# A change to a kernel

A Trainium2 kernel in raw Bass. Each change is traced through the code before it is run; then its result is given, and at the end why.

## The inputs

From the reference program:

~~~python
D_MODEL = 1024
BATCH = 1
SEQ = 512
DEPTH = 2
SB_HEADS = 8
SB_HEAD_DIM = 64
SB_WIDTH = SB_HEADS * SB_HEAD_DIM
DIFF_HEADS = 4
DIFF_QK_DIM = 64
DIFF_V_DIM = 2 * DIFF_QK_DIM
DIFF_QK_WIDTH = DIFF_HEADS * 2 * DIFF_QK_DIM
DIFF_V_WIDTH = DIFF_HEADS * DIFF_V_DIM
ROPE_THETA = 500000.0
ROT_DIM = DIFF_QK_DIM // 4
Q_BLOCK = 128
IN_COLS = 3 * SB_WIDTH + 2 * DIFF_QK_WIDTH + DIFF_V_WIDTH + 2 * D_MODEL
PEER_HEADS = 8
PEER_N_KEYS = 128
PEER_N_EXPERTS = PEER_N_KEYS * PEER_N_KEYS
PEER_TOPK = 16
PEER_QUERY_DIM = 256
PEER_HALF_DIM = PEER_QUERY_DIM // 2
PEER_CHUNK = 128
NORM_EPS = 1e-6
kernel_name = "hybrid_sb_diffattn_peer_adaln"
_drawn_inputs = setup_inputs
def setup_inputs(seed: int = 0) -> dict:
    key = jax.random.key(seed)
    ks = jax.random.split(key, 20)
    f32 = jnp.float32
    D = D_MODEL
    nrm = lambda k, shape, s: jax.random.normal(k, shape, f32) * s
    return {
        "x": nrm(ks[0], (BATCH, SEQ, D), 1.0),
        "c": nrm(ks[1], (BATCH, D), 1.0),
        "norm1_g": 1.0 + nrm(ks[2], (DEPTH, D), 0.02),
        "norm2_g": 1.0 + nrm(ks[3], (DEPTH, D), 0.02),
        "ada_w": nrm(ks[4], (DEPTH, D, 6 * D), 0.5 * D ** -0.5),
        "ada_b": nrm(ks[5], (DEPTH, 6 * D), 0.02),
        "w_in": nrm(ks[6], (DEPTH, D, IN_COLS), D ** -0.5),
        "gate_b": nrm(ks[7], (DEPTH, 2 * D), 0.02),
        "diff_lambda": nrm(ks[8], (DEPTH, 4, DIFF_QK_DIM), 0.1),
        "diff_subln_g": 1.0 + nrm(ks[9], (DEPTH, DIFF_V_DIM), 0.02),
        "w_branch_sb": nrm(ks[10], (DEPTH, SB_WIDTH, D), SB_WIDTH ** -0.5),
        "w_branch_diff": nrm(ks[11], (DEPTH, DIFF_V_WIDTH, D), DIFF_V_WIDTH ** -0.5),
        "w_out": nrm(ks[12], (DEPTH, D, D), D ** -0.5),
        "peer_wq": nrm(ks[13], (DEPTH, D, PEER_HEADS * PEER_QUERY_DIM), D ** -0.5),
        "peer_subkeys": nrm(ks[14], (DEPTH, PEER_HEADS, 2, PEER_N_KEYS, PEER_HALF_DIM), PEER_HALF_DIM ** -0.5),
        "peer_u": nrm(ks[15], (DEPTH, PEER_N_EXPERTS, D), D ** -0.5),
        "peer_v": nrm(ks[16], (DEPTH, PEER_N_EXPERTS, D), 1.0),
        "final_g": 1.0 + nrm(ks[17], (D,), 0.02),
    }
def setup_inputs(seed=0):
    import zlib
    import numpy as np
    out = dict(_drawn_inputs(seed))
    spreads = {}
    factors = {'gate_b': 4.031, 'diff_subln_g': 3.279, 'final_g': 2.872}
    for name, (base, spread) in spreads.items():
        noise = np.random.default_rng([zlib.crc32(name.encode()), seed]).standard_normal(out[name].shape)
        drawn = base * np.exp(spread * noise) if base else spread * noise
        out[name] = __import__('jax').numpy.asarray(drawn.astype(out[name].dtype))
    for name, factor in factors.items():
        out[name] = (out[name] * factor).astype(out[name].dtype)
    return out
~~~

## The kernel

This version passes the check below. Parts that the changes do not touch are left out, as marked.

~~~python
import math
from contextlib import ExitStack
import numpy as np
import concourse.bass as bass
from concourse import mybir
F32 = mybir.dt.float32
U32 = mybir.dt.uint32
ALU = mybir.AluOpType
ACT = mybir.ActivationFunctionType
AX = mybir.AxisListType
P = 128
D = 1024
KD = D // P
SEQ = 512
CH = SEQ // P
# ... lines 16 to 18 left out
MT = D // P
N_KEYS = 128
N_EXPERTS = N_KEYS * N_KEYS
HEADS = 8
TOPK = 16
# ... lines 24 to 30 left out
GATE1, SHIFT2, GAIN2, GATE2, SHIFT1, GAIN1 = range(6)
RING = 8
V_PE = 8
LOWEST = -3.0e38
LAM_INIT = [0.8 - 0.6 * math.exp(-0.3 * i) for i in range(DEPTH)]
IDENT, NEG_UPPER, NEG_ONES, STRICT, NEG_MASK, ROPE_PERM = range(6)
# ... lines 37 to 58 left out
A_RING = 0
# ... lines 60 to 62 left out
A_PEER_SUM = 24832
# ... lines 64 to 68 left out
def build(nc, io, out):
    with ExitStack() as ctx:
        def sb(name, shape, dt=F32):
            return ctx.enter_context(nc.sbuf_tensor(name, shape, dt))
        def sem(name):
            return ctx.enter_context(nc.semaphore(name))
        ps = ctx.enter_context(nc.psum_tensor("ps", [P, 8, 512], F32))
        x = sb("x_res", [P, CH, D])
        hT = sb("hT", [P, KD, SEQ])
        mod = sb("mod", [P, 6, D])
        g_row = sb("g_row", [P, D])
        h_row = sb("h_row", [P, D])
        const = sb("const", [P, N_CONST, P])
        ones = sb("ones", [P, P])
        cos_t = sb("cos_t", [P, SEQ])
        sin_t = sb("sin_t", [P, SEQ])
        c_raw = sb("c_raw", [P, KD])
        c_sig = sb("c_sig", [P, KD])
        c_act = sb("c_act", [P, KD])
        lam_sum = sb("lam_sum", [P, 2])
        lam_exp = sb("lam_exp", [P, 2])
        lam_init = sb("lam_init", [P, DEPTH])
        lam_rest = sb("lam_rest", [P, DEPTH])
        neg_lam = sb("neg_lam", [P, 1])
        g_sub = sb("g_sub", [P, P])
        gate_b = sb("gate_b", [P, 2 * MT])
        ss = sb("ss", [P, CH])
        root0 = sb("root0", [P, CH])
        rstd = sb("rstd", [P, CH])
        newton = sb("newton", [P, 2, CH])
        eps = sb("eps", [P, 1])
        nmax = sb("nmax", [P, 8])
        zsum = sb("zsum", [P, 8])
        rz = sb("rz", [P, 8])
        yss = sb("yss", [P, CH])
        yroot0 = sb("yroot0", [P, CH])
        yr = sb("yr", [P, CH])
        arena = sb("arena", [P, ARENA])
# ... lines 107 to 122 left out
        L = part(A_L, 2, CH, SEQ)
# ... lines 124 to 141 left out
        ring_u = part(A_RING, RING, D)
        ring_v = part(A_RING + RING * D, RING, D)
        scores = part(A_SCORES, CH, 2, N_KEYS)
        peer_sum = part(A_PEER_SUM, CH, D)
        h2 = part(A_H2, CH, D)
        at = [A_TOPK]
        def small(*dims):
            v = part(at[0], *dims)
            at[0] += int(np.prod(dims))
            assert at[0] <= A_SCORES
            return v
        sc_work = small(2, N_KEYS)
        cand = small(TOPK, TOPK)
        cand_work = small(TOPK, TOPK)
# ... lines 156 to 168 stand in the diff
        diag = small(V_PE, P)
# ... lines 170 to 178 stand in the diff
            "c_in const_in x_in c_sig_done c_act_done zeros_done layer_done small_in lam_summed lam_exped g_in "
            "norm_gain bias_in mod_mm mod_evac acc_done sq_done sq2_done norm_h tr_done hT_ev "
            "q_ev k_ev v_ev dqraw_ev dkraw_ev dv_mm dv_ev rope_mm dq_ready dk_ready "
# ... lines 182 to 189 stand in the diff
        proj = [sem(f"proj{i}") for i in range(6)]
        m_in = [sem(f"m_in{i}") for i in range(2)]
        m_mm = [sem(f"m_mm{i}") for i in range(2)]
        q_in = [sem(f"q_in{i}") for i in range(2)]
        u_in = [sem(f"u_in{i}") for i in range(RING)]
        v_in = [sem(f"v_in{i}") for i in range(RING)]
        def C(n):
            return const[:, n, :]
# ... lines 198 to 201 left out
        def _(sp):
            def park():
                sp.sem_inc(S["parked_sp"], 1)
# ... lines 205 to 211 left out
            def load_half(half, slot):
                sp.dma_start(ada_w[slot], io["ada_w"][bass.ds(half, 1)]
# ... lines 214 to 223 left out
            def load_g(l, which):
                sp.wait_ge(S["norm_gain"], l * 2 + which + 1)
                park()
                sp.dma_start(g_row[:, :], io["norm_g"][bass.ds(l * 2 + which, 1), :]
                             .partition_broadcast(P).rearrange("p a d -> p (a d)")).then_inc(S["g_in"], 16)
            with sp.Fori(0, DEPTH) as l:
                sp.wait_ge(S["layer_done"], l + 1)
                park()
                sp.dma_start(lam_raw[:, :, :], io["lam"][bass.ds(l, 1)].partition_broadcast(P)
                             .rearrange("p a b c -> p (a b) c")).then_inc(S["small_in"], 16)
                sp.dma_start(g_sub[:, :], io["g_sub"][bass.ds(l, 1), :].partition_broadcast(P)
                             .rearrange("p a d -> p (a d)")).then_inc(S["small_in"], 16)
                sp.dma_start(gate_b[:, :], io["gate_b"][bass.ds(l, 1)]
# ... lines 237 to 239 left out
                park()
                with sp.Fori(0, TURNS) as t:
                    i = l * TURNS + t
                    n0 = FIRST_BLOCKS + TURN_BLOCKS * i
                    def load_turn_half(b):
                        half = 2 * n0 + b
                        sp.wait_ge(S["acc_done"], half - 2)
                        park()
                        load_half(half, (2 * FIRST_BLOCKS + b) % 3)
                    def load_w(g):
                        sp.wait_ge(proj[g], i + 1)
                        park()
                        sp.dma_start(w_qkv[:, g], io["w_qkv"][bass.ds(i * 6 + g, 1)]
# ... lines 253 to 256 left out
                    sp.dma_start(bias0[0:1, :, :], io["ada_b"][:, bass.ds(n0 * 512, TURN_BLOCKS * 512)]
# ... lines 258 to 264 left out
                park()
                with sp.Fori(0, MT // 2) as m2:
                    for s in range(2):
                        sp.wait_ge(m_mm[s], 4 * (l * (MT // 2) + m2) + 4)
                        park()
                        sp.dma_start(w_m[:, s], io["w_m"][bass.ds(l * MT + m2 * 2 + s, 1)]
                                     .rearrange("a p k n -> p (a k) n")).then_inc(m_in[s], 16)
                    sp.wait_ge(S["yd_ev"], TURNS * l + TURNS + 1)
                    park()
                    sp.dma_start(w_out[:, bass.ds(m2 * 2, 2), :], io["w_out"][bass.ds(l, 1), :, bass.ds(m2 * 2, 2)]
                                 .rearrange("a p k n -> p (a k) n")).then_inc(S["wout_in"], 16)
                for s in range(2):
                    sp.wait_ge(m_mm[s], 4 * (MT // 2) * (l + 1) + 4)
                    park()
                with sp.Fori(0, HEADS) as hq:
                    for c in range(2):
                        n = (l * HEADS + hq) * 2 + c
                        sp.wait_ge(S["sc_done"], n + 1)
                        park()
                        sp.dma_start(q_w[:, c], io["w_q"][bass.ds(n, 1)]
                                     .rearrange("a p k n -> p (a k) n")).then_inc(q_in[c], 16)
            sp.wait_ge(S["layer_done"], DEPTH + 1)
            park()
            sp.dma_start(g_row[:, :], io["final_g"].partition_broadcast(P)).then_inc(S["g_in"], 16)
            for ch in range(CH):
                sp.wait_ge(S["out_ready"], ch + 1)
                sp.dma_start(out.rearrange("b (c p) d -> p (b c) d", p=P)[:, ch, :], h2[:, ch, :]).then_inc(S["out_done"], 16)
            sp.wait_ge(S["out_done"], 16 * CH)
        @block.tensor
        def _(pe):
            def park():
                pe.sem_inc(S["parked_pe"], 1)
            for g in range(6):
                pe.sem_inc(proj[g], 1)
            for s in range(2):
                pe.sem_inc(m_mm[s], 4)
# ... lines 301 to 307 stand in the diff
                pe.matmul(ps[:, 6, :], ones[:, :], mod_acc[:, slot, :], start=True, stop=True).then_inc(S["mod_mm"], 1)
            def transposes(l, which, ch, h):
                n = l * 2 * CH + which * CH + ch
                pe.wait_ge(S["norm_h"], n + 1)
                for half in range(2):
                    bank = TR_BANK[ch] + half
                    if ch == 3:
                        pe.wait_ge(S["hT_ev"], 2 * n + half - 3)
                    for k in range(4):
                        kk = 4 * half + k
                        last = pe.transpose(ps[:, bank, k * P:(k + 1) * P], h[:, ch, kk * P:(kk + 1) * P], C(IDENT))
                    last.then_inc(S["tr_done"], 1)
            def out_rows(l, c, n):
# ... lines 321 to 325 left out
                last.then_inc(S["wo_done"], 1)
            def first_query(l):
                pe.wait_ge(S["hT_ev"], 4 * CH * l + 2 * CH + 2)
                for c in range(2):
                    pe.wait_ge(q_in[c], 16 * l * HEADS + 16)
# ... lines 331 to 333 left out
                    last.then_inc(S["query0_done"], 1)
            def first_scores(l):
                for c in range(2):
                    pe.wait_ge(S["qst0_ev"], 2 * l + c + 1)
                    pe.matmul(ps[:, 6 + c, 0:P], q_st[:, c, 0:P], q_w[:, c, KD, :],
                              start=True, stop=True).then_inc(S["sc0_done"], 1)
# ... lines 340 to 344 left out
            def query(l, head, c):
                n = (l * HEADS + head) * 2 + c
                pe.wait_ge(q_in[c], 16 * (l * HEADS + head) + 16)
                pe.wait_ge(S["qst_ev"], n + 1)
                for k in range(KD):
                    last = pe.matmul(ps[:, 2 + c, :], q_w[:, c, k, :], hT[:, k, :], start=(k == 0), stop=(k == KD - 1))
                last.then_inc(S["query_done"], 1)
            def head_scores(l, head):
                for c in range(2):
                    n = (l * HEADS + head) * 2 + c
                    pe.wait_ge(S["qst_ev"], n + 3)
                    pe.wait_ge(S["sc_ev"], n + 1)
                    for ch in range(CH):
                        last = pe.matmul(ps[:, 4 + c, ch * P:(ch + 1) * P], q_st[:, c, ch * P:(ch + 1) * P],
                                         q_w[:, c, KD, :], start=True, stop=True)
# ... lines 360 to 374 stand in the diff
                        last.then_inc(S["v_pe"], 1)
            def project_v(g, bank, chunks):
                for c in chunks:
                    for k in range(KD):
                        last = pe.matmul(ps[:, bank, c * P:(c + 1) * P], hT[:, k, c * P:(c + 1) * P],
                                         w_qkv[:, g, k, :], start=(k == 0), stop=(k == KD - 1))
                return last
# ... lines 382 to 385 left out
            def mix(i, last_turn):
# ... lines 387 to 394 left out
                def piece(u):
# ... lines 396 to 407 left out
                    if u == 5:
                        pe.wait_ge(S["dqraw_ev"], i + 1)
                        pe.matmul(ps[:, 0, :], C(ROPE_PERM), dq_raw, start=True, stop=True).then_inc(S["rope_mm"], 1)
                    if u == 6:
                        pe.wait_ge(S["dkraw_ev"], i + 1)
                        pe.matmul(ps[:, 1, :], C(ROPE_PERM), dk_raw, start=True, stop=True).then_inc(S["rope_mm"], 1)
# ... lines 414 to 418 left out
                for u in range(2 * CH + 2):
# ... lines 420 to 431 left out
                    if 1 <= u <= 2 * CH:
# ... lines 433 to 441 left out
                        last = pe.matmul(ps[:, bank, 0:qcols(kb)], C(NEG_UPPER), L[:, h, kb, 0:qcols(kb)],
                                         start=False, stop=(kb == CH - 1))
                        for kk in range(kb + 1, CH):
                            last = pe.matmul(ps[:, bank, (kk - kb) * P:qcols(kb)], C(NEG_ONES),
# ... lines 446 to 459 left out
                for step in range(CH + 3):
# ... lines 461 to 477 left out
                    if 1 <= step <= CH:
# ... lines 479 to 484 left out
                        for kb in range(q + 1):
                            last = pe.transpose(ps[:, 4 + q % 2, kb * P:(kb + 1) * P],
                                                prob[:, 2 * (q % 2), kb * P:(kb + 1) * P], C(IDENT))
# ... lines 488 to 506 left out
                    if step >= 3:
# ... lines 508 to 511 left out
                        pe.transpose(ps[:, 7, q * P:(q + 1) * P], y_n[:, q % 2, :], C(IDENT)).then_inc(S["yt_done"], 1)
# ... lines 513 to 515 left out
            with pe.Fori(0, DEPTH) as l:
# ... lines 517 to 519 left out
                park()
                project(l * TURNS, 1, 1)
                with pe.Fori(0, TURNS - 1) as t:
# ... lines 523 to 525 left out
                park()
                with pe.Fori(0, MT // 2) as m2:
                    for s in range(2):
                        m = l * MT + m2 * 2 + s
                        pe.wait_ge(m_in[s], 16 * (l * (MT // 2) + m2) + 16)
                        pe.wait_ge(S["merged_done"], m + 1)
                        for b, (k0, n, rhs) in enumerate(((0, KD, hT), (KD, KD, hT), (16, 4, y_sb), (20, 4, y_d))):
                            for k in range(n):
                                last = pe.matmul(ps[:, 4 * s + b, :], w_m[:, s, k0 + k, :], rhs[:, k, :],
                                                 start=(k == 0), stop=(k == n - 1))
                            last.then_inc(m_mm[s], 1)
                pe.wait_ge(S["merged_done"], MT * l + MT + 2)
# ... lines 538 to 553 left out
                park()
                query(l, 0, 0)
                query(l, 0, 1)
                head_scores(l, 0)
                with pe.Fori(0, HEADS - 1) as hd:
                    peer_head(l, hd, False)
                peer_head(l, HEADS - 1, True)
        @block.scalar
        def _(act):
            def park():
                act.sem_inc(S["parked_act"], 1)
            def start_root(dst, total, n):
                act.drain()
                act.activation(dst, total, ACT.Ln, scale=1.0 / n, bias=eps[:, :])
                act.drain()
                return act.activation(dst, dst, ACT.Exp, scale=-0.5)
            act.sem_inc(S["p_exp"], 1)
            act.sem_inc(S["wt_ev"], 1)
            act.sem_inc(S["yd_ev"], 1)
            act.sem_inc(S["qst_ev"], 2)
            act.sem_inc(S["sc_ev"], 2)
            act.wait_ge(S["c_in"], 16)
            act.activation(c_sig[:, :], c_raw[:, :], ACT.Sigmoid).then_inc(S["c_sig_done"], 1)
            def mod_evac(n, place):
                act.wait_ge(S["mod_mm"], n + 1)
                park()
                act.copy(mod[:, :, :].rearrange("p a d -> p (a d)")[:, bass.ds(place * 512, 512)],
                         ps[:, 6, :]).then_inc(S["mod_evac"], 1)
            def square_sum(ch):
                act.activation(h_row[:, :], x[:, ch, :], ACT.Square, accum_out=ss[:, ch:ch + 1])
# ... lines 584 to 595 left out
            def norm2(l):
                for ch in range(CH):
# ... lines 598 to 600 left out
                    if ch == 1:
                        for c in range(2):
                            act.wait_ge(S["sc0_done"], 2 * l + c + 1)
                            act.copy(scores[:, 0, c, :], ps[:, 6 + c, 0:P]).then_inc(S["sc0_ev"], 1)
                    if ch < 2:
                        hT_out(l, 1, ch)
                    if ch == 0:
                        for c in range(2):
                            act.wait_ge(S["query0_done"], 2 * l + c + 1)
                            act.copy(q_st[:, c, 0:P], ps[:, 6 + c, 0:P]).then_inc(S["qst0_ev"], 1)
                hT_out(l, 1, 2)
                hT_out(l, 1, 3)
            def stage_query(l, head, c):
                n = (l * HEADS + head) * 2 + c
                act.wait_ge(S["query_done"], n + 1)
# ... lines 616 to 643 stand in the diff
                n0 = FIRST_BLOCKS + TURN_BLOCKS * i
                mod_evac(n0, TURN_BLOCKS * t)
                act.wait_ge(proj[2], i + 2)
                act.copy(sb_v, ps[:, 7, :]).then_inc(S["v_ev"], 1)
                mod_evac(n0 + 1, TURN_BLOCKS * t + 1)
                for u in range(2 * CH + 1):
                    if u == 1:
                        mod_evac(n0 + 2, TURN_BLOCKS * t + 2)
                    if u < 2 * CH:
# ... lines 653 to 658 left out
                        act.activation(soft[:, u % 2, 0:n], soft[:, u % 2, 0:n], ACT.Exp, scale=-1.0)
                        act.drain()
                        act.activation(soft[:, u % 2, 0:n], soft[:, u % 2, 0:n], ACT.Ln, bias=1.0).then_inc(S["ln_done"], 1)
# ... lines 662 to 667 left out
                    if u >= 1:
# ... lines 669 to 672 left out
                        act.activation(w_att[:, b % 2, 0:n], ps[:, 4 + b % 2, 0:n], ACT.Exp).then_inc(S["w_exp"], 1)
                act.wait_ge(S["dv_mm"], i + 1)
                act.copy(d_v[:, 0:2 * P], ps[:, 7, 0:2 * P]).then_inc(S["dv_ev"], 1)
                for step in range(CH + 2):
# ... lines 677 to 679 left out
                    if step < CH:
                        for c in range(2):
# ... lines 682 to 686 left out
                            act.activation(prob[:, 2 * (step % 2) + c, 0:n], ps[:, 2 + c, 0:n], ACT.Exp,
                                           bias=nmax[:, v:v + 1], accum_out=zsum[:, v:v + 1]).then_inc(S["p_exp"], 1)
# ... lines 689 to 693 left out
                    if step >= 2:
                        q = step - 2
                        act.wait_ge(S["y_done"], CH * i + q + 3)
                        act.activation(junk_y, ps[:, Y_BANK[q], q * P:(q + 1) * P], ACT.Square,
                                       accum_out=yss[:, q:q + 1])
                        start_root(yroot0[:, q:q + 1], yss[:, q:q + 1], P).then_inc(S["y_sq"], 1)
                act.wait_ge(S["yt_done"], CH * i + CH)
                park()
                act.copy(y_d[:, bass.ds(t, 1), :].rearrange("p a n -> p (a n)"), ps[:, 7, :]).then_inc(S["yd_ev"], 1)
            act.preload_act_table_set("natural_log_exp_and_others")
# ... lines 704 to 707 left out
            with act.Fori(0, DEPTH) as l:
                act.wait_ge(S["layer_done"], l + 1)
                park()
                act.preload_act_table_set("natural_log_exp_and_others")
                norm1(l)
                act.wait_ge(S["lam_summed"], l + 1)
                act.activation(lam_exp[:, :], lam_sum[:, :], ACT.Exp).then_inc(S["lam_exped"], 1)
                with act.Fori(0, TURNS) as t:
                    mix(l * TURNS + t, t)
                with act.Fori(0, MT // 2) as m2:
                    for s in range(2):
                        m = l * MT + m2 * 2 + s
                        act.wait_ge(S["merged_done"], m + 1)
                        for b in range(2):
                            act.wait_ge(m_mm[s], 4 * (l * (MT // 2) + m2) + b + 5)
                            park()
                            act.activation(sig[:, s, b, :], ps[:, 4 * s + b, :], ACT.Sigmoid,
# ... lines 725 to 737 stand in the diff
                act.activation(h_row[:, :], x[:, ch, :], ACT.Square, accum_out=ss[:, ch:ch + 1])
                act.drain()
            start_root(root0[:, :], ss[:, :], D).then_inc(S["out_sq"], 1)
        @block.gpsimd
        def _(pool):
            def park():
                pool.sem_inc(S["parked_pool"], 1)
            with pool.Fori(0, DEPTH) as l:
                with pool.Fori(0, TURNS) as t:
                    i = l * TURNS + t
                    for u in range(2 * CH):
                        pool.wait_ge(S["w_exp"], 8 * i + u + 1)
                        park()
# ... lines 751 to 782 stand in the diff
                dve.sem_inc(S["parked_dve"], 1)
            dve.memset(ones[:, :], 1.0)
            dve.memset(eps[:, :], EPS)
            for i in range(DEPTH):
                dve.memset(lam_init[:, i:i + 1], LAM_INIT[i])
# ... lines 788 to 794 stand in the diff
            dve.tensor_tensor(c_act[:, :], c_sig[:, :], c_raw[:, :], ALU.mult)
            dve.drain().then_inc(S["c_act_done"], 1)
            def mod_acc_block(turn, b, slot, bias):
                for half in range(2):
                    at = 2 * b + half
                    dve.wait_ge(ada_in[at % 3], 16 * (2 * turn + at // 3) + 16)
                    cols = slice(half * 256, half * 256 + 256)
                    acc = mod_acc[:, slot, cols]
                    for k in range(KD):
                        last = dve.scalar_tensor_tensor(acc, ada_w[at % 3][:, k, :], c_act[:, k:k + 1],
                                                        bias[:, cols] if k == 0 else acc, ALU.mult, ALU.add)
# ... lines 806 to 808 left out
            def inv_root_mean(dst, start, total, n):
                width = dst.shape[-1]
                a, b = newton[:, 0, 0:width], newton[:, 1, 0:width]
                dve.tensor_scalar(a, total, 1.0 / n, EPS, ALU.mult, ALU.add)
                dve.tensor_tensor(b, start, start, ALU.mult)
                dve.drain()
                dve.tensor_tensor(a, a, b, ALU.mult)
                dve.drain()
                dve.tensor_scalar(a, a, -0.5, 1.5, ALU.mult, ALU.add)
                dve.drain()
                dve.tensor_tensor(dst, start, a, ALU.mult)
                dve.drain()
            def norm_gain(l, which):
                gain = mod[:, GAIN2 if which else GAIN1, :]
                dve.wait_ge(S["g_in"], 32 * l + 16 * which + 16)
                dve.wait_ge(S["mod_evac"], l * MOD_BLOCKS + (MOD_BLOCKS if which else 0) + FIRST_BLOCKS)
                dve.scalar_tensor_tensor(gain, gain, 1.0, g_row[:, :], ALU.add, ALU.mult).then_inc(S["norm_gain"], 1)
            def norm_rows(ch, which, h):
                shift, gain = (mod[:, SHIFT2, :], mod[:, GAIN2, :]) if which else (mod[:, SHIFT1, :], mod[:, GAIN1, :])
                dve.scalar_tensor_tensor(h[:, ch, :], x[:, ch, :], rstd[:, ch:ch + 1], gain, ALU.mult, ALU.mult)
                dve.drain()
                dve.tensor_tensor(h[:, ch, :], h[:, ch, :], shift, ALU.add).then_inc(S["norm_h"], 1)
            def rope(i, which, raw, dst, bank, done):
# ... lines 832 to 835 left out
                dve.tensor_tensor(rope_tmp[:, 0, :], raw, cos_t[:, :], ALU.mult)
                dve.wait_ge(S["rope_mm"], 2 * i + which + 1)
                dve.tensor_tensor(rope_tmp[:, 1, :], ps[:, bank, :], sin_t[:, :], ALU.mult)
                dve.drain()
                dve.tensor_tensor(dst, rope_tmp[:, 0, :], rope_tmp[:, 1, :], ALU.add).then_inc(S[done], 1)
                dve.drain()
            def mix(i, t):
# ... lines 843 to 848 left out
                for u in range(2 * CH + 1):
                    if u >= 1:
# ... lines 851 to 854 left out
                        dve.scalar_tensor_tensor(L[:, h, kb, 0:n], ps[:, 2 + b % 2, 0:n], 0.0, soft[:, b % 2, 0:n],
                                                 ALU.max, ALU.add)
                        dve.drain()
                        dve.tensor_tensor(L[:, h, kb, 0:P], L[:, h, kb, 0:P], C(STRICT), ALU.mult).then_inc(S["L_done"], 1)
# ... lines 859 to 864 left out
                dve.tensor_copy(y_sb[:, bass.ds(t, 1), :].rearrange("p a n -> p (a n)"), ps[:, 6, :]).then_inc(S["ysb_ev"], 1)
                for step in range(CH + 3):
                    if step < CH:
                        for c in range(2):
                            v = 2 * step + c
                            dve.wait_ge(S["s_done"], 8 * i + v + 1)
                            dve.tensor_tensor(ps[:, 2 + c, step * P:(step + 1) * P], ps[:, 2 + c, step * P:(step + 1) * P],
                                              C(NEG_MASK), ALU.add)
# ... lines 873 to 875 left out
                    if 1 <= step <= CH:
# ... lines 877 to 880 left out
                        dve.reciprocal(rz[:, 2 * q:2 * q + 2], zsum[:, 2 * q:2 * q + 2])
                        dve.drain()
                        dve.tensor_scalar(p1, p1, rz[:, 2 * q + 1:2 * q + 2], neg_lam[:, 0:1], ALU.mult, ALU.mult)
                        dve.drain()
                        dve.scalar_tensor_tensor(p0, p0, rz[:, 2 * q:2 * q + 1], p1, ALU.mult, ALU.add).then_inc(S["dw_done"], 1)
                        dve.drain()
                    if step >= 3:
# ... lines 888 to 892 left out
                        dve.scalar_tensor_tensor(y_n[:, q % 2, :], ps[:, Y_BANK[q], q * P:(q + 1) * P], yr[:, q:q + 1], g_sub[:, :],
                                                 ALU.mult, ALU.mult).then_inc(S["yn_done"], 1)
            def topk_pair(vals, idxs, src, work):
                dve.max(vals[:, 0:8], src)
                dve.drain()
                dve.max_index(idxs[:, 0:8], vals[:, 0:8], src)
                dve.match_replace(work, vals[:, 0:8], src, LOWEST)
                dve.drain()
# ... lines 901 to 911 stand in the diff
                dve.tensor_copy(i_top_f, i_top[:, :, :])
                dve.tensor_tensor(cand, s_top[:, 0, :].unsqueeze(2).broadcast_to([P, TOPK, TOPK]),
# ... lines 914 to 922 stand in the diff
                dve.tensor_copy(pos_f, pos_hl[:, :, :])
                dve.drain()
                for c in range(2):
                    dve.tensor_tensor(onehot, pos_f[:, c, :].unsqueeze(2).broadcast_to([P, TOPK, TOPK]),
                                      iota16[:, :].unsqueeze(1).broadcast_to([P, TOPK, TOPK]), ALU.is_equal)
                    dve.drain()
                    dve.tensor_tensor(onehot, onehot, i_top_f[:, c, :].unsqueeze(1).broadcast_to([P, TOPK, TOPK]), ALU.mult)
                    dve.drain()
                    dve.tensor_reduce(sel_f[:, c, :], onehot, AX.X, ALU.add)
# ... lines 932 to 938 stand in the diff
                    dve.wait_ge(S["bias_in"], 16)
                if n == TURN_BLOCKS:
# ... lines 941 to 947 stand in the diff
                    for k in range(TOPK):
                        dve.wait_ge(u_in[k % RING], 32 * J + 16 * (k // RING) + 16)
                        row = ring_u[:, k % RING, :]
# ... lines 951 to 980 stand in the diff
                for c in range(2):
                    dve.tensor_tensor(lam_prod[:, c, :], lam_raw[:, 2 * c, :], lam_raw[:, 2 * c + 1, :], ALU.mult)
                dve.drain()
                dve.tensor_reduce(lam_sum[:, :], lam_prod[:, :, :], AX.X, ALU.add).then_inc(S["lam_summed"], 1)
                dve.tensor_scalar(g_sub[:, :], g_sub[:, :], lam_rest[:, bass.ds(l, 1)], None, ALU.mult)
                norm_gain(l, 0)
# ... lines 987 to 993 left out
                dve.tensor_tensor(neg_lam[:, :], neg_lam[:, :], lam_init[:, bass.ds(l, 1)], ALU.subtract)
                with dve.Fori(0, TURNS) as t:
                    mix(l * TURNS + t, t)
                with dve.Fori(0, MT // 2) as m2:
                    for s in range(2):
                        m = l * MT + m2 * 2 + s
                        for b in range(2):
                            dve.wait_ge(S["sig_done"], 2 * m + b + 1)
                            dve.wait_ge(m_mm[s], 4 * (l * (MT // 2) + m2) + b + 7)
                            dve.tensor_tensor(sig[:, s, b, :], sig[:, s, b, :], ps[:, 4 * s + 2 + b, :], ALU.mult)
                        dve.drain()
                        dve.tensor_tensor(merged[:, bass.ds(m2 * 2 + s, 1), :].rearrange("p a n -> p (a n)"),
                                          sig[:, s, 0, :], sig[:, s, 1, :], ALU.add).then_inc(S["merged_done"], 1)
# ... lines 1007 to 1009 left out
                def residual(c):
                    for n in range(2):
                        cols = slice(n * 512, (n + 1) * 512)
                        dve.wait_ge(S["wo_done"], 2 * CH * l + 2 * c + n + 1)
                        dve.tensor_tensor(out_tmp, ps[:, OUT_BANK[c] + n, :], mod[:, GATE1, cols], ALU.mult)
                        dve.drain()
                        dve.tensor_tensor(x[:, c, cols], x[:, c, cols], out_tmp, ALU.add).then_inc(S["x_upd"], 1)
                        dve.drain()
                    dve.wait_ge(S["sq2_done"], CH * l + c + 1)
                    inv_root_mean(rstd[:, c:c + 1], root0[:, c:c + 1], ss[:, c:c + 1], D)
                    norm_rows(c, 1, h2)
                for c in range(CH - 1):
# ... lines 1022 to 1033 stand in the diff
            inv_root_mean(rstd[:, :], root0[:, :], ss[:, :], D)
            for ch in range(CH):
                dve.scalar_tensor_tensor(h2[:, ch, :], x[:, ch, :], rstd[:, ch:ch + 1], g_row[:, :],
                                         ALU.mult, ALU.mult).then_inc(S["out_ready"], 1)
def shape_constants():
    i, j = np.arange(P)[:, None], np.arange(P)[None, :]
    const = np.zeros((P, N_CONST, P), np.float32)
    const[:, IDENT] = i == j
# ... lines 1042 to 1055 left out
    return {"const": const, "cos": cos_t, "sin": sin_t, "iota16": np.arange(TOPK, dtype=np.float32)}
def lay_out(a):
    L = DEPTH
    w_in = a["w_in"].reshape(L, KD, P, -1)
    groups = w_in[..., :6 * 512].reshape(L, KD, P, 6, TURNS, P)
    gates = w_in[..., 6 * 512:].reshape(L, KD, P, 2, MT, P)
    b_sb = a["w_branch_sb"].reshape(L, 4, P, MT, P)
    b_d = a["w_branch_diff"].reshape(L, 4, P, MT, P)
    w_m = np.concatenate([gates[:, :, :, 0], gates[:, :, :, 1], b_sb, b_d], axis=1)
    wq = a["peer_wq"].reshape(L, KD, P, 2 * HEADS, P).transpose(0, 3, 2, 1, 4)
    sub = a["peer_subkeys"].reshape(L, 2 * HEADS, N_KEYS, P).transpose(0, 1, 3, 2)[:, :, :, None, :]
    ada_w = a["ada_w"].reshape(L, KD, P, 2 * MOD_BLOCKS, 256).transpose(0, 3, 2, 1, 4).reshape(-1, P, KD, 256)
    return {
        "x": a["x"][0],
        "c": a["c"].reshape(KD, P).T,
        "norm_g": np.stack([a["norm1_g"], a["norm2_g"]], axis=1).reshape(2 * L, D),
# ... lines 1072 to 1076 left out
        "w_q": np.concatenate([wq, sub], axis=3).reshape(-1, P, KD + 1, P),
# ... lines 1078 to 1099 left out
~~~

## The check

Each version is built for the chip and then run in the instruction-level simulator with its race detector on. The run must end, and the outputs must be finite and agree with the reference within bounds. A version can fail by a data race, a semaphore race, a deadlock, NaN or inf, wrong values, a read of memory that it has not written, or a refusal by the build. The simulator fills memory that was never written with NaN and refuses most reads of bytes that still belong to an earlier tile.

## Change 1, to the kernel above

~~~diff
--- before.py
+++ after.py
@@ -156,13 +156,13 @@
         onehot = small(TOPK, TOPK)
         s_top = small(2, TOPK)
         i_top_f = small(2, TOPK)
-        best = small(TOPK)
+        best = small(CH, TOPK)
         pos_f = small(2, TOPK)
         sel_f = small(2, TOPK)
-        gexp = small(TOPK)
-        gsum = small(1)
+        gexp = small(CH, TOPK)
+        gsum = small(CH)
         rsum = small(1)
-        nbest = small(1)
+        nbest = small(CH)
         dots = small(TOPK)
         gel = small(TOPK)
         coef = small(TOPK)
@@ -170,9 +170,7 @@
         i_top = sb("i_top", [P, 2, TOPK], U32)
         pos = sb("pos", [P, TOPK], U32)
         pos_hl = sb("pos_hl", [P, 2, TOPK], U32)
-        idx_next = sb("idx_next", [P, TOPK], U32)
-        idx_u = sb("idx_u", [P, TOPK], U32)
-        idx_v = sb("idx_v", [P, TOPK], U32)
+        idx = sb("idx", [P, CH, TOPK], U32)
         iota16 = sb("iota16", [P, TOPK])
         expert0 = sb("expert0", [P, DEPTH])
         S = {n: sem(n) for n in (
@@ -182,8 +180,8 @@
             "z_done  ln_done L_done b_done w_exp w_masked pv_done ysb_ev "
             "s_done max_done p_exp dw_done wt_done wt_ev y_done y_sq yn_done yt_done yd_ev "
             "sig_done merged_done wout_in wo_done x_upd "
-            "query0_done qst0_ev sc0_done sc0_ev query_done qst_ev sc_done sc_ev topk_done idx_taken gate_exp dots_done gelu_done coef_done diag_done "
-            "idx_u_set u_used v_dve v_pe v_added out_sq out_ready out_done "
+            "query0_done qst0_ev sc0_done sc0_ev query_done qst_ev sc_done sc_ev topk_done gate_exp dots_done gelu_done coef_done diag_done "
+            "u_used v_dve v_pe v_added out_sq out_ready out_done "
             "parked_act parked_dve parked_pool parked_pe parked_sp").split()}
         ada_in = [sem(f"ada_in{i}") for i in range(3)]
         w_in = [sem(f"w_in{i}") for i in range(6)]
@@ -301,7 +299,7 @@
             pe.sem_inc(S["pv_done"], 2)
             pe.sem_inc(S["y_done"], 2)
             pe.sem_inc(S["sc_done"], 2)
-            pe.sem_inc(S["v_pe"], 1)
+            pe.sem_inc(S["v_pe"], V_PE)
             def mod_block(n, slot):
                 pe.wait_ge(S["acc_done"], 2 * n + 2)
                 pe.wait_ge(S["mod_evac"], n)
@@ -360,15 +358,15 @@
                     last.then_inc(S["sc_done"], 1)
             def peer_head(l, hd, last_head):
                 for ch in range(CH):
-                    if not last_head and 1 <= ch <= 2:
-                        query(l, hd + 1, ch - 1)
-                    if not last_head and ch == CH - 1:
+                    if not last_head and ch < 2:
+                        query(l, hd + 1, ch)
+                    if not last_head and ch == 1:
                         head_scores(l, hd + 1)
                     J = (l * HEADS + hd) * CH + ch
                     pe.wait_ge(S["v_added"], J + 1)
                     pe.wait_ge(S["diag_done"], 8 * J + 8)
                     for k in range(V_PE):
-                        pe.wait_ge(v_in[k], 32 * J + 16)
+                        pe.wait_ge(v_in[k], 32 * J + 32)
                         for n in range(2):
                             last = pe.matmul(ps[:, n, :], diag[:, k, :], ring_v[:, k, n * 512:(n + 1) * 512],
                                              start=(k == 0), stop=(k == V_PE - 1))
@@ -616,28 +614,35 @@
                 act.wait_ge(S["sc_done"], n + 1)
                 act.copy(q_st[:, c, :], ps[:, 2 + c, :]).then_inc(S["qst_ev"], 1)
             def stage_scores(l, head, ch0):
+                if ch0 == 0:
+                    act.wait_ge(S["topk_done"], (l * HEADS + head) * CH)
                 for c in range(2):
                     act.wait_ge(S["sc_done"], (l * HEADS + head) * 2 + c + 3)
                     act.copy(scores[:, ch0:CH, c, :], ps[:, 4 + c, ch0 * P:SEQ].rearrange("p (c n) -> p c n", c=CH - ch0)
                              ).then_inc(S["sc_ev"], 1)
-            def gates(J):
+            def gates(J, ch):
                 act.wait_ge(S["topk_done"], J + 1)
-                act.activation(gexp, best, ACT.Exp, bias=nbest, accum_out=gsum).then_inc(S["gate_exp"], 1)
-            def peer_head(l, hd, last_head):
+                act.activation(gexp[:, ch, :], best[:, ch, :], ACT.Exp, bias=nbest[:, ch:ch + 1],
+                               accum_out=gsum[:, ch:ch + 1]).then_inc(S["gate_exp"], 1)
+            def peer_head(l, hd, first_head, last_head):
                 for ch in range(CH):
                     J = (l * HEADS + hd) * CH + ch
-                    if not last_head and 1 <= ch <= 2:
-                        stage_query(l, hd + 1, ch - 1)
-                    if not last_head and ch == CH - 1:
+                    if not last_head and ch < 2:
+                        stage_query(l, hd + 1, ch)
+                    if not last_head and ch == 2:
                         stage_scores(l, hd + 1, 0)
                     act.wait_ge(S["dots_done"], J + 1)
                     act.activation(gel, dots, ACT.Gelu).then_inc(S["gelu_done"], 1)
                     act.wait_ge(S["coef_done"], J + 1)
-                    act.wait_ge(S["v_pe"], 8 * J + 1)
+                    act.wait_ge(S["v_pe"], V_PE * J + V_PE)
                     for k in range(V_PE):
-                        act.activation(diag[:, k, :], C(IDENT), ACT.Copy, scale=coef[:, k:k + 1]).then_inc(S["diag_done"], 1)
-                    if not (last_head and ch == CH - 1):
-                        gates(J + 1)
+                        act.activation(diag[:, k, :], C(IDENT), ACT.Copy,
+                                       scale=coef[:, V_PE + k:V_PE + k + 1]).then_inc(S["diag_done"], 1)
+                    if first_head and ch == 0:
+                        gates(J + 1, 1)
+                    if not (last_head and ch >= CH - 2):
+                        gates(J + 2, (ch + 2) % CH)
+                        act.preload_act_table_set("gelu_and_others")
             def mix(i, t):
                 act.wait_ge(proj[0], i + 2)
                 act.mul(sb_q, ps[:, 0, :], SCALE).then_inc(S["q_ev"], 1)
@@ -725,13 +730,14 @@
                                            bias=gate_b[:, bass.ds(b * MT + m2 * 2 + s, 1)]).then_inc(S["sig_done"], 1)
                 act.preload_act_table_set("natural_log_exp_and_others")
                 norm2(l)
-                gates(l * HEADS * CH)
+                gates(l * HEADS * CH, 0)
                 stage_query(l, 0, 0)
                 stage_query(l, 0, 1)
                 stage_scores(l, 0, 1)
-                with act.Fori(0, HEADS - 1) as hd:
-                    peer_head(l, hd, False)
-                peer_head(l, HEADS - 1, True)
+                peer_head(l, 0, True, False)
+                with act.Fori(1, HEADS - 1) as hd:
+                    peer_head(l, hd, False, False)
+                peer_head(l, HEADS - 1, False, True)
             act.preload_act_table_set("natural_log_exp_and_others")
             act.wait_ge(S["layer_done"], DEPTH + 1)
             for ch in range(CH):
@@ -751,32 +757,44 @@
                         pool.affine_select(out=w_att[:, u % 2, 0:P], in_=w_att[:, u % 2, 0:P], compare_op=ALU.is_gt,
                                            fill=0.0, base=0, pattern=[[1, P]], channel_multiplier=-1
                                            ).then_inc(S["w_masked"], 1)
-                with pool.Fori(0, CH * HEADS) as j:
-                    J = l * CH * HEADS + j
-                    pool.wait_ge(S["topk_done"], J + 1)
-                    pool.wait_ge(S["u_used"], 2 * RING * J + RING)
-                    park()
-                    pool.tensor_copy(idx_u[:, :], idx_next[:, :]).then_inc(S["idx_u_set"], 1)
-                    pool.wait_ge(S["idx_u_set"], J + 1)
-                    for k in range(TOPK):
+                def u_rows(J, ch, k0):
+                    for k in range(k0, k0 + RING):
                         pool.wait_ge(S["u_used"], TOPK * J + k + 1)
                         park()
                         pool.indirect_dma_start(out=ring_u[:, k % RING, :], out_offset=None, in_=io["u"],
-                                                in_offset=bass.IndirectOffsetOnAxis(ap=idx_u[:, k:k + 1], axis=0)
+                                                in_offset=bass.IndirectOffsetOnAxis(ap=idx[:, ch, k:k + 1], axis=0)
                                                 ).then_inc(u_in[k % RING], 16)
-                    pool.wait_ge(S["v_dve"], RING * J + RING)
-                    park()
-                    pool.tensor_copy(idx_v[:, :], idx_next[:, :]).then_inc(S["idx_taken"], 1)
-                    pool.wait_ge(S["idx_taken"], J + 1)
-                    for k in range(TOPK):
+                def v_rows(J, ch, k0):
+                    for k in range(k0, k0 + RING):
                         if k < RING:
-                            pool.wait_ge(S["v_dve"], RING * J + k + 1)
+                            pool.wait_ge(S["v_pe"], V_PE * J + k + 1)
                         else:
-                            pool.wait_ge(S["v_pe"], RING * J + k - RING + 2)
+                            pool.wait_ge(S["v_dve"], RING * J + k - RING + 1)
                         park()
                         pool.indirect_dma_start(out=ring_v[:, k % RING, :], out_offset=None, in_=io["v"],
-                                                in_offset=bass.IndirectOffsetOnAxis(ap=idx_v[:, k:k + 1], axis=0)
+                                                in_offset=bass.IndirectOffsetOnAxis(ap=idx[:, ch, k:k + 1], axis=0)
                                                 ).then_inc(v_in[k % RING], 16)
+                def peer_head(hd, last_head):
+                    for ch in range(CH):
+                        J = (l * HEADS + hd) * CH + ch
+                        after = not (last_head and ch == CH - 1)
+                        u_rows(J, ch, RING)
+                        if after:
+                            pool.wait_ge(S["topk_done"], J + 2)
+                            park()
+                            u_rows(J + 1, (ch + 1) % CH, 0)
+                        v_rows(J, ch, RING)
+                        if after:
+                            v_rows(J + 1, (ch + 1) % CH, 0)
+                pool.wait_ge(S["topk_done"], l * HEADS * CH + 1)
+                park()
+                u_rows(l * HEADS * CH, 0, 0)
+                pool.wait_ge(S["wo_done"], 2 * CH * l + 2 * CH)
+                park()
+                v_rows(l * HEADS * CH, 0, 0)
+                with pool.Fori(0, HEADS - 1) as hd:
+                    peer_head(hd, False)
+                peer_head(HEADS - 1, True)
         @block.vector
         def _(dve):
             def park():
@@ -788,7 +806,7 @@
                 dve.memset(lam_rest[:, i:i + 1], 1.0 - LAM_INIT[i])
                 dve.memset(expert0[:, i:i + 1], float(i * N_EXPERTS))
             for name, n in (("layer_done", 1), ("norm_gain", 1), ("dq_ready", 1), ("dk_ready", 1),
-                            ("merged_done", 2), ("v_added", 1), ("u_used", RING), ("v_dve", RING)):
+                            ("merged_done", 2), ("v_added", 1), ("u_used", RING)):
                 dve.sem_inc(S[name], n)
             dve.memset(bias_first, 0.0).then_inc(S["zeros_done"], 1)
             dve.wait_ge(S["c_sig_done"], 1)
@@ -901,11 +919,7 @@
                 dve.max(vals[:, 8:16], work)
                 dve.drain()
                 dve.max_index(idxs[:, 8:16], vals[:, 8:16], work)
-            def topk(l, ch, count):
-                if count is not None:
-                    dve.wait_ge(S["idx_taken"], count)
-                    dve.wait_ge(S["gate_exp"], count)
-                    park()
+            def topk(l, ch):
                 for c in range(2):
                     topk_pair(s_top[:, c, :], i_top[:, c, :], scores[:, ch, c, :], sc_work[:, c, :])
                 dve.drain()
@@ -914,9 +928,9 @@
                                   s_top[:, 1, :].unsqueeze(1).broadcast_to([P, TOPK, TOPK]), ALU.add)
                 dve.drain()
                 flat = cand.rearrange("p a b -> p (a b)")
-                topk_pair(best, pos[:, :], flat, cand_work.rearrange("p a b -> p (a b)"))
-                dve.drain()
-                dve.tensor_scalar(nbest, best[:, 0:1], -1.0, None, ALU.mult)
+                topk_pair(best[:, ch, :], pos[:, :], flat, cand_work.rearrange("p a b -> p (a b)"))
+                dve.drain()
+                dve.tensor_scalar(nbest[:, ch:ch + 1], best[:, ch, 0:1], -1.0, None, ALU.mult)
                 dve.tensor_scalar(pos_hl[:, 0, :], pos[:, :], 4, None, ALU.logical_shift_right)
                 dve.tensor_scalar(pos_hl[:, 1, :], pos[:, :], 15, None, ALU.bitwise_and)
                 dve.drain()
@@ -932,7 +946,7 @@
                     dve.drain()
                 dve.scalar_tensor_tensor(sel_f[:, 0, :], sel_f[:, 0, :], float(N_KEYS), sel_f[:, 1, :], ALU.mult, ALU.add)
                 dve.drain()
-                dve.tensor_scalar(idx_next[:, :], sel_f[:, 0, :], expert0[:, bass.ds(l, 1)], None,
+                dve.tensor_scalar(idx[:, ch, :], sel_f[:, 0, :], expert0[:, bass.ds(l, 1)], None,
                                   ALU.add).then_inc(S["topk_done"], 1)
             for n in range(FIRST_BLOCKS):
                 if n == 0:
@@ -941,7 +955,16 @@
                     dve.wait_ge(S["mod_mm"], 1)
                 mod_acc_block(0, n, n % TURN_BLOCKS, bias_first[:, n, :])
             dve.wait_ge(S["mod_mm"], FIRST_BLOCKS)
-            def peer_head(l, hd, last_head):
+            def add_pe_rows(J, ch):
+                dve.wait_ge(S["v_pe"], V_PE * J + 2 * V_PE)
+                dve.tensor_tensor(peer_sum[:, ch, :], peer_sum[:, ch, :], ps[:, 0:2, :].rearrange("p a n -> p (a n)"),
+                                  ALU.add).then_inc(S["v_added"], 1)
+            def add_to_x(ch):
+                dve.drain()
+                dve.tensor_tensor(peer_sum[:, ch, :], peer_sum[:, ch, :], mod[:, GATE2, :], ALU.mult)
+                dve.drain()
+                dve.tensor_tensor(x[:, ch, :], x[:, ch, :], peer_sum[:, ch, :], ALU.add)
+            def peer_head(l, hd, first_head, last_head):
                 for ch in range(CH):
                     J = (l * HEADS + hd) * CH + ch
                     total = peer_sum[:, ch, :]
@@ -951,30 +974,34 @@
                         dve.tensor_tensor_reduce(row, row, h2[:, ch, :], 1.0, 0.0, ALU.mult, ALU.add,
                                                  dots[:, k:k + 1]).then_inc(S["u_used"], 1)
                     dve.drain().then_inc(S["dots_done"], 1)
+                    if first_head and ch == 0:
+                        dve.wait_ge(S["sc_ev"], 2 * l * HEADS + 4)
+                        park()
+                        topk(l, 1)
+                    else:
+                        add_pe_rows(J - 1, (ch - 1) % CH)
                     dve.wait_ge(S["gate_exp"], J + 1)
-                    dve.reciprocal(rsum, gsum)
+                    dve.reciprocal(rsum, gsum[:, ch:ch + 1])
                     dve.drain()
                     dve.wait_ge(S["gelu_done"], J + 1)
-                    dve.scalar_tensor_tensor(coef, gel, rsum, gexp, ALU.mult, ALU.mult).then_inc(S["coef_done"], 1)
-                    if ch < CH - 1:
-                        dve.wait_ge(S["sc_ev"], 2 * (l * HEADS + hd) + 4)
-                        topk(l, ch + 1, J + 1)
+                    dve.scalar_tensor_tensor(coef, gel, rsum, gexp[:, ch, :], ALU.mult, ALU.mult).then_inc(S["coef_done"], 1)
+                    dve.drain()
+                    for k in range(RING):
+                        dve.wait_ge(v_in[k], 32 * J + 16)
+                        dve.scalar_tensor_tensor(total, ring_v[:, k, :], coef[:, k:k + 1], total,
+                                                 ALU.mult, ALU.add).then_inc(S["v_dve"], 1)
+                        dve.drain()
+                    if last_head and ch > 0:
+                        add_to_x(ch - 1)
+                    if ch < 2:
+                        topk(l, ch + 2)
                     elif not last_head:
                         dve.wait_ge(S["sc_ev"], 2 * (l * HEADS + hd + 1) + 4)
-                        topk(l, 0, J + 1)
-                    for k in range(V_PE, TOPK):
-                        dve.wait_ge(v_in[k % RING], 32 * J + 32)
-                        dve.scalar_tensor_tensor(total, ring_v[:, k % RING, :], coef[:, k:k + 1], total,
-                                                 ALU.mult, ALU.add).then_inc(S["v_dve"], 1)
-                        dve.drain()
-                    dve.wait_ge(S["v_pe"], 8 * J + 8 + 1)
-                    dve.tensor_tensor(total, total, ps[:, 0:2, :].rearrange("p a n -> p (a n)"),
-                                      ALU.add).then_inc(S["v_added"], 1)
-                    if last_head:
-                        dve.drain()
-                        dve.tensor_tensor(total, total, mod[:, GATE2, :], ALU.mult)
-                        dve.drain()
-                        dve.tensor_tensor(x[:, ch, :], x[:, ch, :], total, ALU.add)
+                        park()
+                        topk(l, ch - 2)
+                if last_head:
+                    add_pe_rows((l * HEADS + hd) * CH + CH - 1, CH - 1)
+                    add_to_x(CH - 1)
             with dve.Fori(0, DEPTH) as l:
                 dve.memset(bias0, 0.0).then_inc(S["zeros_done"], 1)
                 dve.wait_ge(S["small_in"], 48 * l + 48)
@@ -1022,12 +1049,13 @@
                     residual(c)
                 dve.wait_ge(S["sc0_ev"], 2 * l + 2)
                 park()
-                topk(l, 0, None)
+                topk(l, 0)
                 residual(CH - 1)
                 dve.memset(peer_sum, 0.0)
-                with dve.Fori(0, HEADS - 1) as hd:
-                    peer_head(l, hd, False)
-                peer_head(l, HEADS - 1, True)
+                peer_head(l, 0, True, False)
+                with dve.Fori(1, HEADS - 1) as hd:
+                    peer_head(l, hd, False, False)
+                peer_head(l, HEADS - 1, False, True)
                 dve.drain().then_inc(S["layer_done"], 1)
             dve.wait_ge(S["g_in"], 32 * DEPTH + 16)
             dve.wait_ge(S["out_sq"], 1)
~~~

### Trace

1. Hunks in order.
 - Small buffers: `best`, `gexp`, `gsum`, `nbest` gain a CH dimension.
 - `idx` [P, CH, TOPK] replaces `idx_next`, `idx_u`, `idx_v`.
 - Semaphores `idx_taken` and `idx_u_set` go; `v_pe` starts at V_PE = 8 instead of 1; `v_dve` starts at 0 instead of 8.
 - PE: queries move to ch 0 and 1, `head_scores` to ch 1. PE now consumes the second half of the v rows (`v_in` 32J+32).
 - ACT: scores are staged at ch 2 behind a `topk_done` wait, `gates` runs two units ahead, `diag` takes `coef[8..15]`, and a gelu table preload is added.
 - Pool: `u_rows` and `v_rows` are interleaved one unit ahead, and the first v rows wait on `wo_done`.
 - DVE: `topk` is two ahead, the PE rows are added one unit late, DVE takes v rows 0..7, and `add_to_x` is split out.

2. Space and names. The small region grows by 48+48+3+3 = 102 floats under `assert at[0] <= A_SCORES`. A_TOPK and A_SCORES are left out, so that total cannot be formed. `idx` takes 256 B per partition where the three old tiles took 192 B. No removed name survives in the printed lines. The new operands are legal: `coef[:, 8+k:9+k]`, `gsum[:, ch:ch+1]` and `nbest[:, ch:ch+1]` are [P,1] SBUF operands, and `add_pe_rows` has a single PSUM input.

3. Does every unit get its topk, in J order? Before the loop comes `topk(l, 0)` (unit 0). Head 0 ch 0 runs `topk(l, 1)`, then `topk(l, 2)`; ch 1 runs chunk 3; ch 2 and 3 run chunks 0 and 1 of the next head. The last head runs only chunks 2 and 3. That makes 32 per layer, in order, so `topk_done` J+1 names unit J.
 Gates: 1 before, 1 extra in head 0, and 30 from `not (last_head and ch >= CH - 2)`, which is 32 in order.

4. `scores` readiness. `sc_ev` starts at 2 and gains 2 per head. Head 0 waits for 2lH+4, and the next head for 2(lH+hd+1)+4 at both ch 2 and ch 3; both counts are met by exactly the two wanted copies. Can ACT overwrite `scores` while chunk 3 of the old head is still being read? `stage_scores(l, hd+1, 0)` waits for `topk_done` at 4(lH+hd+1), which is the old head's chunk 3 finished. That closes it.

5. v counts. Init 8, one increment per k per unit: unit J-1's k-th matmul pair makes `v_pe` 8J+k+1, which is the wait for refilling slot k with unit J's first half. For J = 0 the initial 8 covers k = 0..7. The second half waits for `v_dve` 8J+(k-8)+1, reached when DVE has used row k-8 of J. DVE waits for `v_in` 32J+16, PE for 32J+32. Is one semaphore shared by two DMAs in flight? The second fill of a slot is issued only after DVE waited for the first, so no partial count mixes.
 Layer 1 begins at J = 32: `v_pe` is 8+256 = 264 and k = 0 needs 257. This agrees.

6. u rows. Init 8. Second-half k = 8 of J waits for 16J+9, which is row 0 of J used; first-half k = 0 of J+1 waits for 16J+17, which is row 8 of J used. DVE's `u_in` waits are 32J+16 and 32J+32. Consistent.

7. `idx` with both copies removed: can topk overwrite indices that a gather still reads? Unit J+4 shares the slot of J and is written by DVE near the end of unit J+2. By then `add_pe_rows(J+1)` has waited for v_pe 8(J+1)+16, so PE finished J+1 and, in order, J. PE had waited for all of J's second-half `v_in`, and DVE itself waited for the first half and the u rows. All gathers of J have landed.

8. `best`, `nbest`, `gexp`, `gsum` without the old `gate_exp` wait inside topk. The topk for J+4 follows DVE's wait for `gate_exp` J+3, so ACT has read J's values. ACT writes `gexp` for J+2 only after `topk_done` J+3; that increment follows DVE's coef and drain of J-2, the previous reader of the slot. Closed.

9. `coef` and `diag`. Could DVE rewrite `coef` for J+1 while ACT still scales with `coef[8..15]` of J? `add_pe_rows(J)` precedes the new coef and waits for PE to end J; PE waits for `diag_done` 8J+8. ACT's overwrite of `diag` waits for `v_pe` 8J+8, all of J-1. `dots` and `gel` are held by `gelu_done` J+1 and `dots_done`.

10. PSUM banks 0 and 1. PE unit J waits for `v_added` J+1; init 1 and one increment per unit make that the addition of J-1. DVE's add waits for all eight k of J-1. The first unit skips the add, and the final `add_pe_rows` restores 32 per layer, so layer 1 meets 33 for J = 32. Banks 2 to 5 keep the `qst_ev`, `sc_ev` and `sc_done` guards; the query moving to ch 0 still waits for `qst_ev` n+1.

11. Deadlock walk, first unit. Pool issues u 0..7, waits for `wo_done` 8l+8, issues v 0..7, then u 8..15 as DVE frees slots. DVE finishes dots and runs `topk(l, 1)`, so Pool's wait for `topk_done` J+2 is met. `gate_exp` 1 came from `gates(..., 0)`. ACT computes gelu, DVE coef, DVE consumes v 0..7, then topk chunk 2 lets ACT's `gates(J + 2, ...)` pass. Pool gathers v 8..15, and PE runs.
 Middle: PE ch 1 waits in `head_scores` for ACT's second `stage_query`, which ACT reaches after gates of ch 0; that needs only DVE's ch 0 end, which depends on PE's J-1, not on PE's ch 1. ACT ch 2 waits for the scores PE issued at ch 1. Last unit: no `after` work, and DVE's final add waits for PE only. No cycle.

12. DVE neighbours. `add_pe_rows` follows `dve.drain()` for dots; the preceding v loop drains after each row. `add_to_x` opens with a drain and is placed after the v loop. Each topk's temporaries are separated from the next by dots drains. The Trainium skill warns that same-engine read-after-write on VectorE is unsafe without a wait; `coef` is followed by the new `dve.drain()` before its use as a scalar.

13. ACT tables. `gelu_and_others` is a named set, and the skill's scalar page says cheap functions such as copy sit in every set. Exp in `gates` comes before the preload.

14. The early ring_v fill. Formerly v rows came after `u_rows` 8..15, so after DVE had passed `residual(CH - 1)`. Now they need only `topk_done` and `wo_done` 8l+8. PE's reads of w_out and merged are then over, but `out_tmp` is still in use by DVE. Does it lie in floats 8192..16383? Its placement is left out; no printed line shows an overlap.

15. Weighing. All counts, reuse distances and waits close on printed lines. The riskiest access is the first v gather before the last residual, closed for the matmul operands by `pool.wait_ge(S["wo_done"], 2 * CH * l + 2 * CH)` and open only for unseen `out_tmp`; after it comes the small-region assert. The forecast is a pass, with a data race as the leading alternative.

Verdict before the run: it passes the check (chance of passing: 77 in 100).

### Result

The version passed the check. It also gave the right result on a Trainium2 chip.

## Why change 1 passed

A near version failed with a data race:

~~~text
RaceCondition: Single-core race (core 0)
WRITE(arena) without proper synchronization with prior op READ(arena) which is PE instruction #1027, but this WRITE is only synchronized with PE instructions through #1018. The current op is SDMA packets on SWDGE queue 0 (qPoolDynamic) engines 0,1,2,3,4,5,6,7,8,9,10,11,12,13,14,15 (#8 on engine 0).
Prior Instruction I-1335 :  PE Matmult wait:S[hT_ev]>=R[PE_tmp_1263] out=[dt.float32@ps_set+512:[[4096, 128], [1, 512]]] in=[dt.float32@arena_set+8704:[[34304, 128], [1, 512]], dt.float32@arena_set+25216:[[34304, 128], [1, 128]]] start_tensor_calc=True stop_tensor_calc=False tile_size=(128, 128) tile_position=(0, 0) 
[cut]
~~~

From that version to this one:

~~~diff
--- before.py
+++ after.py
@@ -790,4 +790,6 @@
                 park()
                 u_rows(l * HEADS * CH, 0, 0)
+                pool.wait_ge(S["wo_done"], 2 * CH * l + 2 * CH)
+                park()
                 v_rows(l * HEADS * CH, 0, 0)
                 with pool.Fori(0, HEADS - 1) as hd:
@@ -975,4 +977,5 @@
                     if first_head and ch == 0:
                         dve.wait_ge(S["sc_ev"], 2 * l * HEADS + 4)
+                        park()
                         topk(l, 1)
                     else:
@@ -995,4 +998,5 @@
                     elif not last_head:
                         dve.wait_ge(S["sc_ev"], 2 * (l * HEADS + hd + 1) + 4)
+                        park()
                         topk(l, ch - 2)
                 if last_head:
~~~

The most fragile place is the first `v_rows` gather. The change lets Pool issue it before DVE starts the PEER units. `ring_v` begins at `A_RING + RING * D` = 8192. Before this change, v rows followed u rows 8..15, whose `u_used` waits need DVE past `residual(CH - 1)` and so past that layer's last `wo_done`.

The near version lacks the new wait. It also lacks two DVE `park()` calls, which only raise `parked_dve`; no printed line waits on that semaphore. Its message names an SWDGE arena WRITE that is not ordered after a PE READ. That matmul reads 512 floats from 8704, so 8704..9215, the upper half of `ring_v` slot 0, and 128 floats from 25216. The moving operand is likely a half row of `w_out` in `out_rows`; the DMA's exact row is cut, and the placement of `w_out` is left out. The gather was ordered only through PE instruction #1018, while the reader is #1027.

`pool.wait_ge(S["wo_done"], 2 * CH * l + 2 * CH)` closes it. `residual` counts eight `wo_done` per layer, so 8l+8 means all output matmuls of layer l are done. The deciding rule comes from the code's counts and the message: a gather must follow every read of the bytes it replaces. The version passed in the simulator and on the chip; no chip run of the near version is shown.

The trace in hindsight. The forecast was right. Step 14 decided it: the early v fill now needs "only `topk_done` and `wo_done` 8l+8", and that wait covers the matmul reads the near version raced with. One sentence of step 12 is false in one place: in head 0 at ch 0, `topk(l, 1)` and `topk(l, 2)` run in the same unit with no dots drain between them. The drains after `rsum`, after `coef` and in the v loop separate them instead, so the conclusion holds. Steps 2 and 14 left the small-region total and the placement of `out_tmp` open, since those lines are not printed. The build accepted the space, and the race detector reported no conflict with `out_tmp`; where it lies is still not shown. The trace did not ask the same of the first `u_rows`, which has no `wo_done` wait; the detector reported nothing there either.

To carry over. When a prefetch into reused memory is moved earlier, list the waits the old position implied and check that one of them, or a new one with the full count, still follows the last read of the previous contents.
